# A change to a kernel

A Trainium2 kernel in raw Bass. Each change is traced through the code before it is run; then its result is given, and at the end why.

## The inputs

From the reference program:

~~~python
D_MODEL = 2048
BATCH = 1
SEQ = 512
DEPTH = 1
CHUNK = 64
D_RWKV = D_MODEL // 2
D_HGRN = D_MODEL - D_RWKV
RWKV_HEAD = 64
RWKV_HEADS = D_RWKV // RWKV_HEAD
DECAY_RANK = max(32, int(round(1.8 * D_RWKV ** 0.5 / 32)) * 32)
A_RANK = max(32, int(round(1.8 * D_RWKV ** 0.5 / 32)) * 32)
VRES_RANK = max(32, int(round(1.3 * D_RWKV ** 0.5 / 32)) * 32)
HGRN_EXPAND = 128
HGRN_HEADS = D_HGRN // HGRN_EXPAND
HGRN_HEAD_V = D_HGRN // HGRN_HEADS
RWKV_COLS = 4 * D_RWKV + DECAY_RANK + A_RANK
HGRN_COLS = 4 * D_HGRN
IN_COLS = RWKV_COLS + HGRN_COLS
ALPHA = (2 * DEPTH) ** 0.25
BETA = (8 * DEPTH) ** -0.25
LN_EPS = 1e-5
GN_EPS = 64e-5
RMS_EPS = 1e-5
LB_FLOOR = 1e-30
DEPTH_2 = 2
Q_BLOCK = 128
N_MIXERS = 2
EPS = 1e-6
A_HEADS = 16
A_NOPE = 128
A_ROPE = 64
A_QK = A_NOPE + A_ROPE
A_V = 128
A_Q_LORA = 512
A_KV_LORA = 512
A_WIDTH = A_HEADS * A_V
A_IN = A_Q_LORA + A_KV_LORA + A_ROPE + A_WIDTH
ROPE_THETA = 10000.0
B_HEADS = 8
B_HD = 128
B_V = 2 * B_HD
def setup_inputs(seed=0):
    out = dict(first_inputs(seed))
    for name, value in second_inputs(seed + 1).items():
        if name != "x":
            out[name + "_2"] = value
    return out
def setup_inputs(seed=0):
    import zlib
    import numpy as np
    out = dict(_drawn_inputs(seed))
    spreads = {}
    factors = {'w_decay_up': 8.0,
     'a0': 5.928,
     'k_k': 8.0,
     'k_a': 5.586,
     'ln_x_w': 5.898,
     'ln_x_b': 8.0,
     'g_norm_w': 4.612,
     'a_norm_2': 8.0,
     'a_q_norm_2': 8.0,
     'a_kv_norm_2': 8.0,
     'a_q_gain_2': 8.0,
     'a_k_gain_2': 8.0,
     'b_norm_2': 3.537,
     'b_q_gain_2': 6.818,
     'b_k_gain_2': 6.805,
     'b_lambda_q2_2': 11.087,
     'b_subln_2': 62.168,
     'b_lambda_k1_2': 4.473}
    for name, (base, spread) in spreads.items():
        noise = np.random.default_rng([zlib.crc32(name.encode()), seed]).standard_normal(out[name].shape)
        drawn = base * np.exp(spread * noise) if base else spread * noise
        out[name] = __import__('jax').numpy.asarray(drawn.astype(out[name].dtype))
    for name, factor in factors.items():
        out[name] = (out[name] * factor).astype(out[name].dtype)
    return out
~~~

## The kernel

This version passes the check below. Parts that the changes do not touch are left out, as marked.

~~~python
from contextlib import ExitStack
import numpy as np
import concourse.bass as bass
from concourse import mybir
ACT = mybir.ActivationFunctionType
ALU = mybir.AluOpType
AX = mybir.AxisListType
F32 = mybir.dt.float32
F32R = mybir.dt.float32r
I32 = mybir.dt.int32
P = 128
SEQ = 512
D_MODEL = 2048
KB = D_MODEL // P
TB = SEQ // P
# ... lines 16 to 18 left out
PAIRS = D_RWKV // P
# ... lines 20 to 22 left out
A_HEADS, A_NOPE, A_ROPE, A_LORA = 16, 128, 64, 512
# ... lines 24 to 65 left out
H_LEVELS = (64, 32, 16, 8, 4, 2, 1)
def constants():
    i = np.arange(P)
    ident = np.eye(P)
    blocks = (i[:, None] // 64 == i[None, :] // 64)
# ... lines 71 to 78 left out
    row = np.arange(7)[None, :] == 3 + 0 * i[:, None]
    halves = np.arange(4)[None, :] == i[:, None] // 64
    common = np.concatenate([ident, np.ones((P, P)), blocks, rot, inv_freq[i % 32][:, None],
                             np.tile(-slopes, (P, 1)), row, halves], 1)
    s, t = i[:, None] % 64, np.arange(64)[None, :]
    rwkv = [s < t, s <= t, (t % 2 == 1) & (s == t - 1), s == t]
    for m in LEVELS:
        rwkv.append((s // (2 * m) == t // (2 * m)) & ((s // m) % 2 == 1) & ((t // m) % 2 == 0))
# ... lines 87 to 96 stand in the diff
C_IDENT, C_ONES, C_BLOCKS, C_ROT, C_FREQ, C_SLOPE = 0, P, 2 * P, 3 * P, 4 * P, 4 * P + 1
C_ROW = C_SLOPE + B_HEADS
C_HALVES = C_ROW + 7
C_END = C_HALVES + 4
# ... lines 101 to 108 stand in the diff
        self.sem, self.order, self.at = sem, names.split(), 0
        self.n = len(self.order)
        assert len(set(self.order)) == self.n
    def done(self, name, turn=0):
        return turn * self.n + (self.order.index(name) + 2)
    def mark(self, name):
        assert self.order[self.at % self.n] == name, (self.order[self.at % self.n], name)
        self.at += 1
# ... lines 117 to 121 left out
    def after(self, turns=1):
        return turns * self.n + 1
T_LORA = 0
T_RWKV = T_LORA + 1
T_HGRN = T_RWKV + 4 * PAIRS
T_OUT1 = T_HGRN + 4 * H_HEADS
# ... lines 128 to 137 left out
    def take(self, name, cols, dtype=F32):
        t = self.nc.alloc_sbuf_tensor_at(name, [P, cols], dtype, offset=self.at)
        self.at += -(-4 * cols // 32) * 32
        assert self.at <= self.end, (name, self.at - self.end)
        return t
    def over(self, name, other_start, cols, dtype=F32):
        return self.nc.alloc_sbuf_tensor_at(name, [P, cols], dtype, offset=other_start)
def tokens(ap, width):
    return ap.rearrange("p (c t) -> p c t", t=width)
def spread(ap, n, width):
    return ap.unsqueeze(2).to_broadcast([ap.shape[0], n, width])
def repeat(ap, n):
    return ap.unsqueeze(1).to_broadcast([ap.shape[0], n, ap.shape[1]])
def halves(ap, m):
    v = ap.rearrange("p (x h m) -> p x h m", h=2, m=m)
    return v[:, :, 0, :], v[:, :, 1, :]
def build(nc, io):
    stack = ExitStack()
    with stack:
        sem = lambda name: stack.enter_context(nc.semaphore(name))
        steps_of = {"pe": [], "act": [], "dve": []}
        def steps(name, names):
            steps_of[name.split("_")[-1]].append(sem(name))
            return Steps(steps_of[name.split("_")[-1]][-1], names)
# ... lines 162 to 164 left out
        proj = [stack.enter_context(nc.psum_tensor(f"proj{b}", [P, 512], F32)) for b in range(4)]
        work = [stack.enter_context(nc.psum_tensor(f"work{b}", [P, 512], F32)) for b in range(4)]
# ... lines 167 to 183 left out
        ident = common[:, C_IDENT:C_IDENT + P]
# ... lines 185 to 189 left out
        xh, xl = ([tokens(x_parts[b // UNIT_KB][part][:, :], SEQ)[:, b % UNIT_KB] for b in range(KB)]
                  for part in range(2))
        mix_v = tokens(mix[:, :], SEQ)
# ... lines 193 to 205 left out
        tile_free = sem("tile_free")
# ... lines 207 to 220 left out
        def load_unit(sp, unit, slot, parts):
            sp.wait_ge(w_used, unit + 1)
            for dst, src in parts:
                sp.dma_start(dst, src).then_inc(w_loaded[slot], 16)
# ... lines 225 to 233 left out
        def split_weights(pool):
            def split(s, unit, turn, pieces=PIECES):
# ... lines 236 to 241 left out
                for q in range(pieces):
                    pool.wait_ge(hi_done, PIECES * unit + q + 1)
                    pool.tensor_tensor(part(lo_v, s, q), part(raw_v, s, q), part(hi_v, s, q).bitcast(F32),
                                       ALU.subtract).then_inc(w_split, 1)
# ... lines 246 to 263 left out
        def project(pe, unit, tile, bank, slot=0):
# ... lines 265 to 307 left out
        def load_constants(sp):
            def load(dst, src):
                sp.dma_start(dst, src).then_inc(consts_loaded, 16)
# ... lines 311 to 324 left out
        def start_pe(pe):
# ... lines 326 to 341 left out
            pe.transpose(work[0][:, 0:N1], rows1[0:N1, :], ident[0:N1, 0:N1]).then_inc(S1_PE.mark("par1"), 1)
            pe.transpose(work[1][:, 0:N2], rows2[0:N2, :], ident[0:N2, 0:N2]).then_inc(S1_PE.mark("par2"), 1)
            run(part)
            stage_end(pe, 1, [(S1_PE.sem, S1_PE.after())])
        def start_act(act):
            for n in range(KB):
                act.wait_ge(S1_PE.sem, S1_PE.done(f"x{n}"))
                act.activation(x_blocks(0, n), tokens(work[n % 4][:, :], P), ACT.Copy).then_inc(S1_ACT.mark(f"hi{n}"), 1)
            act.wait_ge(S1_PE.sem, S1_PE.done("par1"))
            act.activation(par1[:, 0:N1], work[0][:, 0:N1], ACT.Copy).then_inc(S1_ACT.mark("par1"), 1)
            act.wait_ge(S1_PE.sem, S1_PE.done("par2"))
            act.activation(par2[:, 0:N2], work[1][:, 0:N2], ACT.Copy).then_inc(S1_ACT.mark("par2"), 1)
            act.wait_ge(S1_ACT.sem, S1_ACT.done("par1"))
            act.activation(half1[:, 0:N1], par1[:, 0:N1], ACT.Copy, scale=0.5).then_inc(S1_ACT.mark("half1"), 1)
            act.wait_ge(S1_DVE.sem, S1_DVE.done("lb_d"))
            act.activation(lbt[:, 16:24], lbt[:, 8:16], ACT.Exp).then_inc(S1_ACT.mark("e_lb"), 1)
            act.wait_ge(S1_DVE.sem, S1_DVE.done("lb_rest"))
            act.activation(lbt[:, 56:64], lbt[:, 40:48], ACT.Ln, scale=2.0 ** 60).then_inc(S1_ACT.mark("l_floor"), 1)
            act.activation(lbs[:, 8:16], lbt[:, 48:56], ACT.Ln).then_inc(S1_ACT.mark("l_rest"), 1)
            stage_end(act, 1, [(S1_ACT.sem, S1_ACT.after())])
        def start_dve(dve):
            for n in range(KB):
                dve.wait_ge(S1_ACT.sem, S1_ACT.done(f"hi{n}"))
                dve.tensor_tensor(x_blocks(1, n), tokens(work[n % 4][:, :], P), x_blocks(0, n).bitcast(F32),
                                  ALU.subtract).then_inc(S1_DVE.mark(f"lo{n}"), 1)
# ... lines 367 to 371 left out
            dve.tensor_tensor(lbt[:, 8:16], logits, lbt[:, 0:8], ALU.subtract).then_inc(S1_DVE.mark("lb_d"), 1)
# ... lines 373 to 377 left out
            dve.tensor_tensor(lbt[:, 0:8], lbt[:, 32:40], lbt[:, 32:40], ALU.subtract).then_inc(S1_DVE.mark("lb"), 1)
# ... lines 379 to 386 left out
            dve.tensor_tensor(lbs[:, 16:24], lbs[:, 8:16], lbs[:, 0:8], ALU.subtract).then_inc(S1_DVE.mark("l_diff"), 1)
            stage_end(dve, 1, [(S1_DVE.sem, S1_DVE.after())])
        RSQRT = "half_bits guess rx rh rw rv ry sx sh out_"
        def rsqrt_steps(dve, steps, turn, scratch, y, w, out, tag=""):
            n = out.shape[1]
            x, h = (scratch[:, k * n:(k + 1) * n] for k in range(2))
            done = lambda ins, name: ins.then_inc(steps.mark(tag + name), 1)
# ... lines 394 to 468 left out
        HEADS = (slice(0, 64), slice(64, 128))
# ... lines 470 to 502 left out
        def rwkv_prep_pe(pe, p):
# ... lines 504 to 513 left out
            mm.then_inc(PR_PE.mark("ss"), 1)
# ... lines 515 to 521 left out
            mm.then_inc(PR_PE.mark("inv"), 1)
        def rwkv_within_pe(pe, p):
# ... lines 524 to 545 left out
            for m in LEVELS:
# ... lines 547 to 555 left out
                for c in range(NC_R):
                    for hs in HEADS:
                        _, odd = halves(tri_t[hs, c64(c)], m)
# ... lines 559 to 603 left out
        def rwkv_act(act):
            act.wait_ge(LORA_DVE.sem, LORA_DVE.done("zero_y"))
            tile_done(act, U_LORA + 1)
            act.activation(yt(0), proj[3][:, :], ACT.Copy).then_inc(tile_free, 1)
            act.wait_ge(LORA_DVE.sem, LORA_DVE.done("s"))
            act.activation(wa[0:RANK, :], wa[0:RANK, :], ACT.Tanh).then_inc(lora_tanh, 1)
            def take_tiles(p, tiles):
                for j in tiles:
                    tile_done(act, U_RWKV + 8 * p + 2 * j + 1)
                    act.activation(yt(j), proj[j][:, :], ACT.Copy).then_inc(tile_free, 1)
# ... lines 614 to 626 left out
        def rwkv_prep_act(act, p):
            need = lambda steps, name: act.wait_ge(steps.sem, steps.done(name, p))
            act.activation(lora_s[:, :], lora[:, bass.ds(p * P, P)], ACT.Copy).then_inc(PR_ACT.mark("lora"), 1)
            need(PR_PE, "lin")
            act.activation(a_gate, work[1][:, :], ACT.Tanh, bias=h1("a0", p), scale=0.5).then_inc(PR_ACT.mark("ta"), 1)
            act.activation(log_w, work[2][:, :], ACT.Tanh, bias=h1("w0", p), scale=0.5).then_inc(PR_ACT.mark("tw"), 1)
# ... lines 633 to 637 left out
            act.activation(e_inc, log_l, ACT.Exp).then_inc(PR_ACT.mark("einc"), 1)
            act.activation(e_neg, log_l, ACT.Exp, scale=-1.0).then_inc(PR_ACT.mark("eneg"), 1)
            yield
            need(PR_DVE, "Lx")
            act.activation(e_exc, e_exc, ACT.Exp).then_inc(PR_ACT.mark("eexc"), 1)
        def turn_heads(act, dst, bank):
            for q in range(2):
                for h in range(2):
                    ins = act.activation(dst.rearrange("p (b q d) -> p b q d", q=2, d=64)[HEADS[h], :, q],
# ... lines 647 to 649 left out
        def rwkv_within_act(act, p):
            need = lambda steps, name: act.wait_ge(steps.sem, steps.done(name, p))
            for name, dst, bank in (("Bs", b_t[:, :], 0), ("Vs", v_t[:, :], 3), ("Ks", k_t[:, :], 1)):
                need(RW_PE, name)
                turn_heads(act, dst, bank).then_inc(RW_ACT.mark(name), 1)
            need(RW_DVE, "s_z")
            act.activation(gate, sh[:, Z_], ACT.Tanh, scale=0.5).then_inc(RW_ACT.mark("tz"), 1)
# ... lines 657 to 675 left out
        def rwkv_dve(dve):
            for j in range(4):
                ins = dve.memset(y[:, j * Y0:j * Y0 + 1], 0.0)
            ins.then_inc(LORA_DVE.mark("zero_y"), 1)
            dve.wait_ge(tile_free, T_LORA + 1)
            dve.wait_ge(LORA_DVE.sem, LORA_DVE.done("zero_y"))
            dve.tensor_tensor(diff, y_prev(0), yt(0), ALU.subtract).then_inc(LORA_DVE.mark("d"), 1)
# ... lines 683 to 693 left out
        def shift(dve, p, j, steps, name):
            dve.wait_ge(tile_free, T_RWKV + 4 * p + j + 1)
            dve.wait_ge(steps.sem, steps.so_far(p))
            dve.tensor_tensor(diff, y_prev(j), yt(j), ALU.subtract).then_inc(steps.mark("d_" + name), 1)
# ... lines 698 to 701 left out
        def rwkv_prep_dve(dve, p):
            need = lambda steps, name: dve.wait_ge(steps.sem, steps.done(name, p))
            chain = lambda: dve.wait_ge(PR_DVE.sem, PR_DVE.so_far(p))
            done = lambda ins, name: ins.then_inc(PR_DVE.mark(name), 1)
# ... lines 706 to 726 left out
            done(dve.tensor_tensor_scan(log_l, c_rwkv[:, CR_RESET:CR_RESET + SEQ], log_w, 0.0, ALU.mult, ALU.add), "L")
# ... lines 728 to 736 left out
            done(dve.tensor_scalar(work[1][:, 16:24], work[1][:, 0:8], 1e-24, None, ALU.max), "ss")
# ... lines 738 to 744 left out
            done(dve.tensor_tensor(k_s[:, :], k_mod, e_neg, ALU.mult), "K")
# ... lines 746 to 760 left out
            done(dve.tensor_tensor(ar[:, :, 1, :], tokens(sh[:, R_], 64), tokens(e_inc, 64), ALU.mult), "R")
            yield
            yield from shift(dve, p, V_, PR_DVE, "v")
        def rwkv_within_dve(dve, p):
            need = lambda steps, name: dve.wait_ge(steps.sem, steps.done(name, p))
            chain = lambda: dve.wait_ge(RW_DVE.sem, RW_DVE.so_far(p))
            done = lambda ins, name: ins.then_inc(RW_DVE.mark(name), 1)
# ... lines 768 to 787 left out
            for n, m in enumerate(LEVELS):
                need(RW_PE, f"Y{m}")
                chain()
                done(dve.tensor_tensor(tokens(y_m, 64), tokens(work[0][:, :], 64),
                                       repeat(c_rwkv[:, CR_LEVEL + 64 * n:CR_LEVEL + 64 * (n + 1)], NC_R), ALU.mult),
# ... lines 793 to 797 left out
                _, odd = halves(tri_t, m)
                chain()
                done(dve.tensor_tensor(odd, odd, work[2][:, 0:SEQ // 2].rearrange("p (x m) -> p x m", m=m),
# ... lines 801 to 804 left out
        def rwkv_chunks_dve(dve, p, prep):
            need = lambda steps, name: dve.wait_ge(steps.sem, steps.done(name, p))
            chain = lambda: dve.wait_ge(RW_DVE.sem, RW_DVE.so_far(p))
            done = lambda ins, name: ins.then_inc(RW_DVE.mark(name), 1)
            need(RW_ACT, "Ks")
            for c in range(NC_R):
# ... lines 811 to 822 left out
                new = slice(((c + 1) % 2) * 64, ((c + 1) % 2) * 64 + 64)
# ... lines 824 to 834 left out
            done(dve.tensor_reduce(small[:, 24:32], tokens(work[3][:, :], 64), AX.X, ALU.add), "gmean")
            chain()
            done(dve.scalar_tensor_tensor(tokens(g_cen, 64), spread(small[:, 24:32], NC_R, 64), -1.0 / 64,
                                          tokens(work[3][:, :], 64), ALU.mult, ALU.add), "gcen")
            need(RW_ACT, "gsq")
            done(dve.tensor_reduce(small[:, 24:32], tokens(g_sq, 64), AX.X, ALU.add), "gvar")
# ... lines 841 to 844 left out
            done(dve.tensor_tensor(tokens(g_cen, 64), tokens(g_cen, 64), spread(small[:, 32:40], NC_R, 64), ALU.mult),
# ... lines 846 to 859 left out
        def out_half(pe, st_, i, j, h):
# ... lines 861 to 865 left out
            for k in range(UNIT_KB):
                b = h * UNIT_KB + k
                pe.wait_ge(st_.lo.sem, st_.lo.done(f"lo{b}"))
                mm = multiply(pe, proj[j % 4][:, :], hi_v[:, s, k], lo_v[:, s, k],
# ... lines 870 to 887 left out
        def out_split_act(act, st_, blocks):
            for k in blocks:
                act.activation(st_.o_hi[k], st_.source[:, k], ACT.Copy).then_inc(st_.hi.mark(f"hi{k}"), 1)
        def out_split_dve(dve, st_, blocks):
            for k in blocks:
                dve.wait_ge(st_.hi.sem, st_.hi.done(f"hi{k}"))
                dve.tensor_tensor(st_.o_lo[k], st_.source[:, k], st_.o_hi[k].bitcast(F32),
                                  ALU.subtract).then_inc(st_.lo.mark(f"lo{k}"), 1)
        FIRST, LAST = range(UNIT_KB), range(UNIT_KB, KB)
        def flat(ap):
            return ap.rearrange("p a t -> p (a t)")
        o_hi4 = tokens(nc.alloc_sbuf_tensor_at("o_hi4", [P, KB * SEQ], F32R, offset=stage_start)[:, :], SEQ)
        o_lo4 = tokens(nc.alloc_sbuf_tensor_at("o_lo4", [P, KB * SEQ], F32R, offset=o_start)[:, :], SEQ)
# ... lines 901 to 908 stand in the diff
                hg_steps.append(f"D{H_LEVELS[n + 1]}")
            hg_steps.append(f"Q{m} K{m}")
# ... lines 911 to 917 stand in the diff
        hy = a3.take("hy", 4 * SEQ)
        hyt = tokens(hy[:, :], SEQ)
        sig = a3.take("sig", 2 * SEQ)
# ... lines 921 to 927 stand in the diff
        kd_t = a3.take("kd_tok", SEQ)
# ... lines 929 to 934 stand in the diff
                yield from project(pe, U_HGRN + 8 * h + 2 * j, T_HGRN + 4 * h + j, j, U_HGRN + 2 * j)
        def hgrn_pe(pe):
            part = hgrn_project(pe, 1)
            for parts in hgrn_mix_pe(pe, 0, 14):
                run(part, 2 * parts)
            run(part)
            with pe.Fori(2, H_HEADS) as i:
                part = hgrn_project(pe, i)
                for parts in hgrn_mix_pe(pe, i - 1):
                    run(part, 2 * parts)
                run(part)
            part = out_first_halves(pe, OUT1)
            for parts in hgrn_mix_pe(pe, H_HEADS - 1):
                run(part, 2 * parts)
            run(part)
# ... lines 950 to 959 stand in the diff
            for c in range(TB):
                cs = slice(c * P, (c + 1) * P)
                mm = pe.matmul(work[3][:, cs], ht[2][:, cs], sig[:, cs], start=True, stop=True)
            mm.then_inc(HG_PE.mark("diag"), 1)
# ... lines 964 to 978 stand in the diff
            mm.then_inc(HG_PE.mark("KV"), 1)
            yield 2
            need(HG_DVE, "a1")
            for c in range(TB):
                cs = slice(c * P, (c + 1) * P)
                if c:
                    need(HG_DVE, f"S{c}")
                    pe.matmul(work[0][:, cs], hst[:, (c % 2) * P:(c % 2) * P + P], ht[5][:, cs],
                              start=True, stop=False)
                pe.matmul(work[0][:, cs], i_t[:, cs], att[:, cs], start=(c == 0), stop=True)\
                  .then_inc(HG_PE.mark(f"O{c}"), 1)
            yield 1
            need(HG_ACT, "osq")
            for b in range(TB):
                mm = pe.matmul(work[2][:, b:b + 1], ht[8][:, b * P:(b + 1) * P], ones[:, 0:1], start=True, stop=True)
            mm.then_inc(HG_PE.mark("ss"), 1)
            yield 2
            need(HG_DVE, "out_")
            for b in range(TB):
                mm = pe.transpose(work[3][:, b * P:(b + 1) * P], h_small[:, 4 + b:5 + b].to_broadcast([P, P]), ident)
            mm.then_inc(HG_PE.mark("inv"), 1)
        def hgrn_act(act):
            act.preload_act_table_set("natural_log_exp_and_others")
            act.dma_start(c_hgrn[:, :], io["c_hgrn"]).then_inc(hgrn_consts, 16)
# ... lines 1003 to 1009 stand in the diff
                take_tiles(i)
            hgrn_mix_act(act, H_HEADS - 1)
            OUT1.hi.marked_in_loop(UNIT_KB)
            stage_end(act, 3, [(HG_ACT.sem, HG_ACT.after(H_HEADS))])
        def hgrn_mix_act(act, h):
            need = lambda steps, name: act.wait_ge(steps.sem, steps.done(name, h))
            chain = lambda: act.wait_ge(HG_ACT.sem, HG_ACT.so_far(h))
            step = lambda name, out, in_, func, **kw: act.activation(out, in_, func, **kw)\
                .then_inc(HG_ACT.mark(name), 1)
            t = [x[:, :] for x in ht]
            lb_col = lambda n: lbs[:, bass.ds(8 * n + h, 1)]
            act.activation(flat(o_hi4[:, bass.ds(h, 1), :]), flat(mix_v[:, bass.ds(h, 1), :]), ACT.Copy)\
               .then_inc(OUT1.hi.sem, 1)
            need(HG_DVE, "clip")
            step("e", sig[:, :], sig[:, :], ACT.Exp, scale=-1.0)
            chain()
            step("l", sig[:, :], sig[:, :], ACT.Ln, bias=1.0)
            chain()
            step("s", sig[:, :], sig[:, :], ACT.Exp, scale=-1.0)
            act.wait_ge(tile_free, T_HGRN + 4 * h + HF + 1)
            step("af", t[0], hyt[:, HF], ACT.Abs)
            chain()
# ... lines 1032 to 1037 stand in the diff
            chain()
            step("e2", t[3], t[3], ACT.Exp, scale=-1.0)
            chain()
            step("l2", t[3], t[3], ACT.Ln, bias=1.0)
            need(HG_DVE, "b")
            step("eb", t[6], t[4], ACT.Exp)
            need(HG_DVE, "dl")
# ... lines 1045 to 1064 stand in the diff
            OUT1.lo.marked_in_loop(UNIT_KB)
            stage_end(dve, 3, [(HG_DVE.sem, HG_DVE.after(H_HEADS))])
        def hgrn_mix_dve(dve, h):
            need = lambda steps, name: dve.wait_ge(steps.sem, steps.done(name, h))
            chain = lambda: dve.wait_ge(HG_DVE.sem, HG_DVE.so_far(h))
            done = lambda ins, name: ins.then_inc(HG_DVE.mark(name), 1)
            t = [x[:, :] for x in ht]
            lb_col = lambda n: lbs[:, bass.ds(8 * n + h, 1)]
            dve.wait_ge(tile_free, T_HGRN + 4 * h + 2)
            chain()
            done(dve.tensor_scalar(sig[:, :], hy[:, 0:2 * SEQ], -40.0, None, ALU.max), "clip")
            dve.wait_ge(OUT1.hi.sem, h + 2)
            part = lambda v: flat(v[:, bass.ds(h, 1), :])
            dve.tensor_tensor(part(o_lo4), part(mix_v), part(o_hi4).bitcast(F32), ALU.subtract).then_inc(OUT1.lo.sem, 1)
            need(HG_ACT, "s")
            done(dve.tensor_tensor(sig[:, :], sig[:, :], hy[:, 0:2 * SEQ], ALU.mult), "qz")
# ... lines 1081 to 1087 stand in the diff
            chain()
            done(dve.tensor_tensor(t[1], t[1], t[3], ALU.add), "lf")
            chain()
            done(dve.tensor_tensor_scan(t[4], c_hgrn[:, CH_RESET:CH_RESET + SEQ], t[1], 0.0, ALU.mult, ALU.add), "b")
            need(HG_ACT, "eb")
            done(dve.tensor_tensor(t[5], sig[:, 0:SEQ], t[6], ALU.mult), "qh")
# ... lines 1094 to 1114 stand in the diff
                done(dve.tensor_tensor(odd, odd, masked[:, :].rearrange("p (x m) -> p x m", m=m), ALU.add), f"a{m}")
            differences(0)
            for n, m in enumerate(H_LEVELS):
                if n + 1 < len(H_LEVELS):
                    differences(n + 1)
# ... lines 1120 to 1134 stand in the diff
            need(HG_PE, "KV")
            for c in range(1, TB):
                new = hst[:, (c % 2) * P:(c % 2) * P + P]
                kv = work[1][:, (c - 1) * P:c * P]
                if c == 1:
                    done(dve.tensor_copy(new, kv), "S1")
                else:
                    chain()
                    if c == 3:
                        need(HG_PE, "O1")
                    done(dve.scalar_tensor_tensor(new, hst[:, ((c - 1) % 2) * P:((c - 1) % 2) * P + P],
                                                  t[6][:, c * P - 1:c * P], kv, ALU.mult, ALU.add), f"S{c}")
            need(HG_PE, "ss")
            done(dve.tensor_scalar(work[2][:, 16:20], work[2][:, 0:4], 1.0 / P, RMS_EPS, ALU.mult, ALU.add), "ms")
            rsqrt(dve, HG_DVE, h, work[2][:, 16:24], h_small[:, 0:4], h_small[:, 8:12], h_small[:, 4:8])
            need(HG_PE, "inv")
# ... lines 1151 to 1154 left out
        def token_sums(pe, bank, block, column):
            for b in range(TB):
                mm = pe.matmul(bank[:, bass.ds(column(b), 1)], block[:, b * P:(b + 1) * P], ones[:, 0:1],
                               start=True, stop=True)
            return mm
        STRIP = 32
        def strip(bank, row):
            return bank[row * STRIP:(row + 1) * STRIP, :]
        def row_sums(pe, bank, row, block, left=None, first=True, last=True):
            left = ones[:, 0:STRIP] if left is None else left
            return pe.matmul(strip(bank, row), left, block, start=first, stop=last)
        def rows_by_token(pe, bank, rows):
            pe.sem_inc(pe_waited, 1)
            for b in range(TB):
                mm = pe.transpose(bank[:, b * P:(b + 1) * P], rows[:, b * P:(b + 1) * P], ident)
            return mm
        def rows_in(bank, x, n):
            return bank[:, :].rearrange("p (b r z) -> p r b z", r=4, z=STRIP)[:, x:x + n, :, 0]
        def token_values(pe, bank, values):
            for b in range(TB):
                mm = pe.transpose(bank[:, b * P:(b + 1) * P], values[:, b:b + 1].to_broadcast([P, P]), ident)
# ... lines 1176 to 1179 left out
        res = tokens(a4.take("alpha_x_plus_y", KB * SEQ)[:, :], SEQ)
# ... lines 1181 to 1219 left out
        def out1_dve(dve):
# ... lines 1221 to 1225 left out
            def add_tile(i, j):
# ... lines 1227 to 1230 left out
                dve.scalar_tensor_tensor(res[:, c], res[:, c], ALPHA, proj[j % 4][:, :],
# ... lines 1232 to 1239 left out
                dve.tensor_tensor(d4[:, :], res[:, c], work[1][:, :], ALU.subtract).then_inc(d_made, 1)
# ... lines 1241 to 1289 left out
        MLA_BANK = lambda j: (j + 1) % 4
# ... lines 1291 to 1339 left out
        def lat_act(act):
            pos = io["positions_2"]
            act.dma_start(pos_i[:, :], pos.to_broadcast([P, SEQ])).then_inc(pos_loaded, 16)
            act.dma_start(pos_col_i[:, :], pos.rearrange("a (b t) -> t (a b)", t=P), allow_slow_non_contiguous=True)\
               .then_inc(pos_loaded, 16)
            for k in range(KB):
# ... lines 1346 to 1348 left out
                act.activation(xh[k], mix_v[:, k], ACT.Copy, scale=p2("a_norm", k)).then_inc(LN_ACT.mark(f"hi{k}"), 1)
# ... lines 1350 to 1354 left out
            act.activation(r_all[:, :], work[1][:, :], ACT.Copy).then_inc(LN_ACT.mark("rinv"), 1)
            def gate_tanhs(i):
                for j in range(4):
                    act.wait_ge(tile_free, T_GATE + 4 * i + j + 1)
                    act.activation(g_tanh[j % 2][:, :], g_raw[j % 2][:, :], ACT.Tanh, scale=0.5).then_inc(gate_tanh, 1)
# ... lines 1360 to 1370 left out
            act.activation(ss_rope[:, :], work[0][:, 0:TB], ACT.Copy).then_inc(POS_ACT.mark("ssp"), 1)
# ... lines 1372 to 1383 left out
        def latent_high(act, blocks):
            for k in blocks:
                act.wait_ge(LN2_DVE.sem, LN2_DVE.done(f"n{k}"))
                act.activation(lat_hi[:, k], normed(k), ACT.Copy).then_inc(LN2_ACT.mark(f"hi{k}"), 1)
        def lat_dve(dve):
            chain = lambda: dve.wait_ge(LN_DVE.sem, LN_DVE.so_far())
            done = lambda ins, name: ins.then_inc(LN_DVE.mark(name), 1)
# ... lines 1391 to 1394 left out
            done(dve.tensor_tensor(n_small[:, 16:20], md, md, ALU.mult), "mm")
# ... lines 1396 to 1434 left out
            done = lambda ins, name: ins.then_inc(POS.mark(name), 1)
# ... lines 1436 to 1467 left out
            def scaled(dst, unit, bank):
                tile_done(dve, unit)
                dve.tensor_tensor(dst, bank[:, :], r_all[:, :], ALU.mult).then_inc(tile_free, 1)
# ... lines 1471 to 1522 left out
        def latent_norm(dve, x, name):
            chain = lambda: dve.wait_ge(LN2_DVE.sem, LN2_DVE.so_far())
            done = lambda ins, step: ins.then_inc(LN2_DVE.mark(step), 1)
# ... lines 1526 to 1542 left out
        def lat_weights(sp):
            gates_at = 2 * A_LORA + A_ROPE
            out_weights(sp, GATES, a_w_in[:, gates_at:gates_at + D_MODEL])
            for h in range(2):
                slot = (U_KPE + h) % SLOTS
                src = a_w_in[h * 1024:(h + 1) * 1024, 2 * A_LORA:2 * A_LORA + A_ROPE]\
# ... lines 1549 to 1662 left out
        def mla_scale_pe(pe, p, part):
# ... lines 1664 to 1690 left out
            for h in range(2):
                token_values(pe, work[2 + h], m_small[:, 8 + 4 * h:12 + 4 * h]).then_inc(MA_PE.mark(f"inv{h}"), 1)
# ... lines 1693 to 1737 left out
        def rope_square(act, p):
            tile_done(act, U_MLA + 4 * p + 1)
            act.activation(m_sq[2][:, :], proj[MLA_BANK(2)][:, :], ACT.Square).then_inc(MA_ACT.mark("sq2"), 1)
        def mla_heads_act(act, p, split=lambda blocks: None):
# ... lines 1742 to 1747 left out
            act.activation(m_e[0][:, :], work[2][:, :], ACT.Copy).then_inc(MA_ACT.mark("rows"), 1)
            split(range(3, 4))
            def take_values(h):
                act.wait_ge(tile_free, T_MLA + 7 * p + 5 + h)
                tile_done(act, U_MLA + 4 * p + UNIT_OF[5 + h])
                act.activation(m_vr[h][:, :], proj[MLA_BANK(5 + h)][:, :], ACT.Copy).then_inc(tile_free, 1)
            take_values(0)
            high = lambda out, x, name: act.activation(out, x, ACT.Copy).then_inc(MA_ACT.mark(name), 1)
# ... lines 1756 to 1760 left out
            for h in range(2):
                need(MA_PE, f"vt{h}")
                act.activation(m_vt[h][:, :], work[h][:, :], ACT.Copy).then_inc(MA_ACT.mark(f"vt{h}"), 1)
# ... lines 1764 to 1770 left out
            for k in pipe:
                if k < HB:
                    need(MA_DVE, f"nb{k}")
                    act.activation(m_e[k % 2][:, :], m_sc[k % 2][:, :], ACT.Exp, bias=m_row[:, 2 + k % 2:3 + k % 2],
                                   scale=m_small[:, k:k + 1], accum_out=m_row[:, 4 + k % 2:5 + k % 2])\
# ... lines 1776 to 1792 left out
        def take_tile(dve, p, j):
# ... lines 1794 to 1800 left out
            if j == 2:
                dve.wait_ge(MA_ACT.sem, MA_ACT.done("sq2", p))
                ins = dve.tensor_scalar(dst, proj[MLA_BANK(j)][:, :], p2("q_rope"), None, ALU.mult)
            else:
                ins = dve.tensor_copy(dst, proj[MLA_BANK(j)][:, :])
            ins.then_inc(tile_free, 1)
# ... lines 1807 to 1809 left out
        def mla_heads_dve(dve, p, take_next, split=lambda blocks: None):
            need = lambda steps, name: dve.wait_ge(steps.sem, steps.done(name, p))
            chain = lambda: dve.wait_ge(MA_DVE.sem, MA_DVE.so_far(p))
            done = lambda ins, name: ins.then_inc(MA_DVE.mark(name), 1)
# ... lines 1814 to 1891 left out
        def add_tile(dve, st_, i, j, group=None):
# ... lines 1893 to 1896 left out
            dve.tensor_tensor(out, h, proj[j % 4][:, :], ALU.add).then_inc(tile_free, 1)
# ... lines 1898 to 1929 left out
        def norm_b_high(act, blocks):
            for k in blocks:
                act.activation(xh[k], mix_v[:, k], ACT.Copy, scale=p2("b_norm", k)).then_inc(NB_ACT.mark(f"hi{k}"), 1)
        def norm_b_low(dve, blocks):
            for k in blocks:
                dve.wait_ge(NB_ACT.sem, NB_ACT.done(f"hi{k}"))
                dve.scalar_tensor_tensor(xl[k], mix_v[:, k], p2("b_norm", k), xh[k].bitcast(F32),
                                         ALU.mult, ALU.subtract).then_inc(NB_DVE.mark(f"lo{k}"), 1)
# ... lines 1938 to 2014 left out
        def diff_pe(pe):
# ... lines 2016 to 2026 left out
            pe.wait_ge(DP_DVE.sem, DP_DVE.done("l2"))
# ... lines 2028 to 2044 left out
        def diff_scale_pe(pe, p, part):
# ... lines 2046 to 2062 left out
            for c in range(2):
                token_values(pe, work[2 + c], d_small[:, 8 + 4 * c:12 + 4 * c]).then_inc(DI_PE.mark(f"inv{c}"), 1)
# ... lines 2065 to 2107 left out
        def diff_act(act):
            pos = io["positions_2"]
            act.dma_start(d_pos_i[:, :], pos.to_broadcast([P, SEQ])).then_inc(dpos_loaded, 16)
# ... lines 2111 to 2113 left out
            act.activation(d_r[:, :], work[1][:, :], ACT.Copy).then_inc(NB_ACT.mark("rinv"), 1)
# ... lines 2115 to 2118 left out
            act.activation(lam[:, 2:4], work[2][:, 0:2], ACT.Exp).then_inc(DP_ACT.mark("lexp"), 1)
# ... lines 2120 to 2127 left out
        def diff_heads_act(act, p, before_scores=lambda: None):
# ... lines 2129 to 2134 left out
            act.activation(d_vt[:, 0:SEQ], work[2][:, :], ACT.Copy).then_inc(DI_ACT.mark("rows"), 1)
# ... lines 2136 to 2139 left out
            for c in range(2):
                act.activation(dq_hi[c][:, :], d_q[c][:, :], ACT.Copy).then_inc(DI_ACT.mark(f"hq{c}"), 1)
            def gate_tanh_of(x):
                act.wait_ge(tile_free, T_DIFF + 8 * p + 7 + x)
                act.activation(d_gt[:, :], d_gr[:, :], ACT.Tanh, scale=0.5).then_inc(DI_ACT.mark(f"t{x}"), 1)
            gate_tanh_of(0)
            for c in range(2):
                need(DI_DVE, f"k{c}")
                act.activation(dk_hi[c][:, :], d_k[c][:, :], ACT.Copy).then_inc(DI_ACT.mark(f"hk{c}"), 1)
            before_scores()
            gate_tanh_of(1)
            for k in dpipe:
                if k < TB:
                    for c, x in enumerate("ab"):
# ... lines 2154 to 2156 left out
                        act.activation(d_e[c][:, :], d_sc[c][:, :], ACT.Exp, bias=d_row[:, 2 + c:3 + c],
                                       scale=d_small[:, 4 * c + k:4 * c + k + 1], accum_out=d_row[:, 4 + c:5 + c])\
                           .then_inc(DI_ACT.mark(f"e{x}{k}"), 1)
                if 1 <= k <= TB:
# ... lines 2161 to 2163 left out
                    act.activation(d_pt[:, :], work[2][:, :], ACT.Copy).then_inc(DI_ACT.mark(f"pT{k - 1}"), 1)
                if k >= 2:
                    need(DI_PE, f"V{k - 2}")
                    act.activation(tokens(d_v[:, :], SEQ)[:, :, (k - 2) * P:(k - 1) * P], tokens(work[3][:, 0:256], P),
                                   ACT.Copy).then_inc(DI_ACT.mark(f"o{k - 2}"), 1)
            act.wait_ge(DI_ACT.sem, DI_ACT.so_far(p))
            for x in range(2):
                act.activation(d_sq[x][:, :], d_v[:, x * SEQ:(x + 1) * SEQ], ACT.Square).then_inc(DI_ACT.mark(f"osq{x}"), 1)
        def diff_dve(dve):
# ... lines 2173 to 2175 left out
            done = lambda ins, name: ins.then_inc(DP_DVE.mark(name), 1)
# ... lines 2177 to 2210 left out
        def diff_heads_dve(dve, p, before_scores=lambda: None):
            need = lambda steps, name: dve.wait_ge(steps.sem, steps.done(name, p))
            chain = lambda: dve.wait_ge(DI_DVE.sem, DI_DVE.so_far(p))
            done = lambda ins, name: ins.then_inc(DI_DVE.mark(name), 1)
            gate = lambda x: flat(mix2_v[:, bass.ds(2 * p + x, 1), :])
            rs, nsl = d_small[:, 0:16], d_small[:, 48:56]
            def take(j, dst):
                chain()
                tile_done(dve, U_DIFF + 16 * p + 2 * j + 1)
                dve.tensor_tensor(dst, proj[j % 4][:, :], d_r[:, :], ALU.mult).then_inc(tile_free, 1)
# ... lines 2221 to 2313 left out
        def out3_act(act):
            out_split_act(act, OUT3, LAST)
            with act.Fori(0, KB // 4) as i:
                for b in range(TB):
                    act.wait_ge(OT_PE.sem, OT_PE.done(f"t{b}", i))
                    cols = bass.ds(4 * P * i, 4 * P)
                    act.activation(y_tok_v[:, b, cols], work[b][:, :], ACT.Copy).then_inc(OT_ACT.mark(f"b{b}"), 1)
# ... lines 2321 to 2412 left out
~~~

## The check

Each version is built for the chip and then run in the instruction-level simulator with its race detector on. The run must end, and the outputs must be finite and agree with the reference within bounds. A version can fail by a data race, a semaphore race, a deadlock, NaN or inf, wrong values, a read of memory that it has not written, or a refusal by the build. The simulator fills memory that was never written with NaN and refuses most reads of bytes that still belong to an earlier tile.

## Change 1, to the kernel above

~~~diff
--- before.py
+++ after.py
@@ -87,10 +87,11 @@
     rwkv.append(np.tile(np.arange(SEQ) % CHUNK != 0, (P, 1)))
     rwkv = np.concatenate(rwkv, 1)
     s = i[:, None]
-    hgrn = [ident]
+    hgrn = [ident, ident[::-1]]
     for m in H_LEVELS:
         odd = np.array([c for c in range(P) if (c // m) % 2 == 1])[None, :]
-        hgrn.append((s // (2 * m) == odd // (2 * m)) & ((s // m) % 2 == 0))
+        level = (s // (2 * m) == odd // (2 * m)) & ((s // m) % 2 == 0)
+        hgrn += [level, level[::-1]]
     hgrn.append(np.tile(np.arange(SEQ) % P != 0, (P, 1)))
     hgrn = np.concatenate(hgrn, 1)
     return [np.ascontiguousarray(x, dtype=np.float32) for x in (common, rwkv, hgrn)]
@@ -101,8 +102,8 @@
 CR_AR, CR_PAIR, CR_EYE, CR_LEVEL = 0, 128, 192, 256
 CR_RESET = CR_LEVEL + 64 * len(LEVELS)
 CR_END = CR_RESET + SEQ
-CH_EYE, CH_LEVEL = 0, P
-CH_RESET = CH_LEVEL + 64 * len(H_LEVELS)
+CH_EYE, CH_LEVEL = 0, 2 * P
+CH_RESET = CH_LEVEL + P * len(H_LEVELS)
 CH_END = CH_RESET + SEQ
 class Steps:
     def __init__(self, sem, names):
@@ -901,8 +902,8 @@
         OUT1 = OutStage("out1", 4, U_OUT1, T_OUT1, mix_v, *([v[:, b] for b in range(KB)] for v in (o_hi4, o_lo4)))
         OUT1.o_hi_at = stage_start
         hl = lambda text: " ".join(text.format(m) for m in H_LEVELS)
-        HG_PE = steps("hg_pe", "kd it diag " + hl("L{0}") + " KV O0 O1 O2 O3 ss inv")
-        HG_ACT = steps("hg_act", "e l s af ef lf k dd e2 l2 eb ekd " + hl("E{0}") + " kd it o osq")
+        HG_PE = steps("hg_pe", "it kd diag " + hl("L{0}") + " KV O0 O1 O2 O3 ss inv")
+        HG_ACT = steps("hg_act", "e l s af ef lf it k dd e2 l2 eb ekd " + hl("E{0}").replace("E64", "E64 kd") + " o osq")
         hg_steps = ["clip qz ls lsn mx lf b qh dl kd D64"]
         for n, m in enumerate(H_LEVELS):
             if n + 1 < len(H_LEVELS):
@@ -911,7 +912,6 @@
             hg_steps.append("att" if n == 0 else "m{0} a{0}".format(H_LEVELS[n - 1]))
         hg_steps.append("m1 a1 S1 S2 S3 ms " + RSQRT + " o1 out")
         HG_DVE = steps("hg_dve", " ".join(hg_steps))
-        k_zeroed = sem("k_zeroed")
         hgrn_consts = sem("hgrn_consts")
         a3 = Arena(nc, stage_start + 4 * UNIT_KB * SEQ, nc.sbuf_usable_end)
         c_hgrn = a3.take("c_hgrn", CH_END)
@@ -921,7 +921,7 @@
         ht = [a3.take(f"hg_tmp{n}", SEQ) for n in range(10)]
         de = [a3.take(f"decay{n}", SEQ) for n in range(2)]
         qe = [a3.take(f"q_level{n}", SEQ // 2) for n in range(2)]
-        ke = [a3.take(f"k_level{n}", SEQ) for n in range(2)]
+        ke = [a3.take(f"k_level{n}", SEQ // 2) for n in range(2)]
         masked = a3.take("masked", SEQ // 2)
         att = a3.take("att", SEQ)
         i_t = a3.take("i_tok", SEQ)
@@ -929,6 +929,13 @@
         hst = a3.take("h_state", 2 * P)
         h_small = a3.take("h_small", 3 * 4)
         HQ, HZ, HF, HI = range(4)
+        def in_pairs(v):
+            return v.rearrange("p (g q t) -> p g q t", q=2, t=P)
+        def straight_and_back(v):
+            v = in_pairs(v)
+            return v[:, :, 0], v[:, :, 1, ::-1]
+        def blocks(v, m, h):
+            return v.rearrange("p g (x h m) -> p g x h m", h=2, m=m)[:, :, :, h]
         HGRN_COL = (0, 3 * D_HGRN, D_HGRN, 2 * D_HGRN)
         def hgrn_project(pe, h):
             for j in range(4):
@@ -950,10 +957,13 @@
             stage_end(pe, 3, [(HG_PE.sem, HG_PE.after(H_HEADS))])
         def hgrn_mix_pe(pe, h, before=12):
             need = lambda steps, name: pe.wait_ge(steps.sem, steps.done(name, h))
+            yield 2
             pe.wait_ge(HG_DVE.sem, HG_DVE.after(h))
-            yield before
-            need(HG_DVE, "kd")
-            for name, src, bank in (("kd", ht[9][:, :], 0), ("it", hyt[:, HI], 1)):
+            pe.wait_ge(tile_free, T_HGRN + 4 * h + HI + 1)
+            for name, src, bank in (("it", hyt[:, HI], 1), ("kd", ht[9][:, :], 2)):
+                if name == "kd":
+                    yield before - 2
+                    need(HG_DVE, "kd")
                 for c in range(TB):
                     mm = pe.transpose(work[bank][:, c * P:(c + 1) * P], src[:, c * P:(c + 1) * P], ident)
                 mm.then_inc(HG_PE.mark(name), 1)
@@ -964,15 +974,16 @@
             for n, m in enumerate(H_LEVELS):
                 yield 2
                 need(HG_DVE, f"K{m}")
+                if n == 0:
+                    need(HG_ACT, "kd")
                 if n == 1:
                     need(HG_DVE, "att")
                 if n >= 2:
                     need(HG_DVE, f"m{H_LEVELS[n - 2]}")
-                for c in range(TB):
-                    mm = pe.matmul(work[2 + n % 2][:, c * 64:(c + 1) * 64], ke[n % 2][:, c * P:(c + 1) * P],
-                                   qe[n % 2][:, c * 64:(c + 1) * 64], start=True, stop=True)
+                for g in range(TB // 2):
+                    gs = slice(g * P, (g + 1) * P)
+                    mm = pe.matmul(work[2 + n % 2][:, gs], ke[n % 2][:, gs], qe[n % 2][:, gs], start=True, stop=True)
                 mm.then_inc(HG_PE.mark(f"L{m}"), 1)
-            need(HG_ACT, "it")
             for c in range(TB - 1):
                 cs = slice(c * P, (c + 1) * P)
                 mm = pe.matmul(work[1][:, cs], kd_t[:, cs], i_t[:, cs], start=True, stop=True)
@@ -1003,7 +1014,12 @@
             def take_tiles(h):
                 for j in range(4):
                     tile_done(act, U_HGRN + 8 * h + 2 * j + 1)
-                    act.activation(hyt[:, j], proj[j][:, :], ACT.Copy).then_inc(tile_free, 1)
+                    if j == HI:
+                        for q, out in enumerate(straight_and_back(hyt[:, j])):
+                            ins = act.activation(out, in_pairs(proj[j][:, :])[:, :, q], ACT.Copy)
+                    else:
+                        ins = act.activation(hyt[:, j], proj[j][:, :], ACT.Copy)
+                    ins.then_inc(tile_free, 1)
             take_tiles(0)
             with act.Fori(1, H_HEADS) as i:
                 hgrn_mix_act(act, i - 1)
@@ -1032,6 +1048,8 @@
             step("ef", t[0], t[0], ACT.Exp, scale=-1.0)
             chain()
             step("lf", t[0], t[0], ACT.Ln, bias=1.0)
+            need(HG_PE, "it")
+            step("it", i_t[:, :], work[1][:, :], ACT.Copy)
             need(HG_DVE, "lsn")
             step("k", t[2], t[2], ACT.Exp, bias=lb_col(1))
             step("dd", t[3], t[1], ACT.Abs, bias=lb_col(2))
@@ -1045,20 +1063,18 @@
             step("ekd", t[7], t[7], ACT.Exp)
             for n, m in enumerate(H_LEVELS):
                 need(HG_DVE, f"D{m}")
-                step(f"E{m}", de[n % 2][:, :], de[n % 2][:, :], ACT.Exp)
-            need(HG_PE, "kd")
-            step("kd", kd_t[:, :], work[0][:, :], ACT.Copy)
-            need(HG_PE, "it")
-            step("it", i_t[:, :], work[1][:, :], ACT.Copy)
+                d_even, d_odd = halves(de[n % 2][:, :], m)
+                e_even, e_odd = halves(work[n % 2][:, :], m)
+                act.activation(e_odd, d_odd, ACT.Exp)
+                step(f"E{m}", e_even, d_even, ACT.Exp, scale=-1.0)
+                if n == 0:
+                    need(HG_PE, "kd")
+                    step("kd", kd_t[:, :], work[2][:, :], ACT.Copy)
             need(HG_PE, "O3")
             step("o", t[7], work[0][:, :], ACT.Copy)
             chain()
             step("osq", t[8], t[7], ACT.Square)
         def hgrn_dve(dve):
-            for n in range(2):
-                ins = dve.memset(ke[n][:, :], 0.0)
-            ins.then_inc(k_zeroed, 1)
-            dve.wait_ge(k_zeroed, 1)
             dve.wait_ge(hgrn_consts, 16)
             with dve.Fori(0, H_HEADS) as h:
                 hgrn_mix_dve(dve, h)
@@ -1081,7 +1097,9 @@
             need(HG_ACT, "lf")
             done(dve.scalar_tensor_tensor(t[1], hyt[:, HF], 0.0, t[0], ALU.min, ALU.subtract), "ls")
             chain()
-            done(dve.tensor_tensor(t[2], t[1], hyt[:, HF], ALU.subtract), "lsn")
+            for q, out in enumerate(straight_and_back(t[2])):
+                ins = dve.tensor_tensor(out, in_pairs(t[1])[:, :, q], in_pairs(hyt[:, HF])[:, :, q], ALU.subtract)
+            done(ins, "lsn")
             need(HG_ACT, "dd")
             done(dve.tensor_scalar(t[1], t[1], lb_col(1), lb_col(0), ALU.add, ALU.max), "mx")
             need(HG_ACT, "l2")
@@ -1094,21 +1112,21 @@
             ends = tokens(t[4], P)[:, :, P - 1:P].to_broadcast([P, TB, P])
             done(dve.tensor_tensor(tokens(t[7], P), ends, tokens(t[4], P), ALU.subtract), "dl")
             need(HG_ACT, "ekd")
-            done(dve.tensor_tensor(t[9], t[2], t[7], ALU.mult), "kd")
+            for q, left in enumerate(straight_and_back(t[7])):
+                ins = dve.tensor_tensor(in_pairs(t[9])[:, :, q], in_pairs(t[2])[:, :, q], left, ALU.mult)
+            done(ins, "kd")
             def differences(n):
                 m = H_LEVELS[n]
-                b_even, b_odd = halves(t[4], m)
-                d_even, d_odd = halves(de[n % 2][:, :], m)
-                ref = b_even[:, :, m - 1:m].to_broadcast([P, SEQ // (2 * m), m])
+                b = tokens(t[4], 2 * m)
                 chain()
-                dve.tensor_tensor(d_odd, b_odd, ref, ALU.subtract)
-                done(dve.tensor_tensor(d_even, ref, b_even, ALU.subtract), f"D{m}")
+                done(dve.tensor_tensor(tokens(de[n % 2][:, :], 2 * m), b,
+                                       b[:, :, m - 1:m].to_broadcast([P, SEQ // (2 * m), 2 * m]), ALU.subtract), f"D{m}")
             def add_level(n):
                 m = H_LEVELS[n]
                 need(HG_PE, f"L{m}")
                 chain()
-                done(dve.tensor_tensor(tokens(masked[:, :], 64), tokens(work[2 + n % 2][:, 0:SEQ // 2], 64),
-                                       repeat(c_hgrn[:, CH_LEVEL + 64 * n:CH_LEVEL + 64 * (n + 1)], TB), ALU.mult),
+                done(dve.tensor_tensor(tokens(masked[:, :], P), tokens(work[2 + n % 2][:, 0:SEQ // 2], P),
+                                       repeat(c_hgrn[:, CH_LEVEL + P * n:CH_LEVEL + P * (n + 1)], TB // 2), ALU.mult),
                      f"m{m}")
                 _, odd = halves(att[:, :], m)
                 chain()
@@ -1120,15 +1138,18 @@
                 need(HG_ACT, f"E{m}")
                 if n >= 2:
                     need(HG_PE, f"L{H_LEVELS[n - 2]}")
-                e_even, e_odd = halves(de[n % 2][:, :], m)
+                e_odd = halves(work[n % 2][:, :], m)[1]
                 q_odd = halves(sig[:, 0:SEQ], m)[1]
                 done(dve.tensor_tensor(qe[n % 2][:, :].rearrange("p (x m) -> p x m", m=m), q_odd, e_odd, ALU.mult),
                      f"Q{m}")
-                done(dve.tensor_tensor(halves(ke[n % 2][:, :], m)[0], halves(t[2], m)[0], e_even, ALU.mult), f"K{m}")
+                for q, e in enumerate(straight_and_back(work[n % 2][:, :])):
+                    ins = dve.tensor_tensor(blocks(tokens(ke[n % 2][:, :], P), m, q), blocks(in_pairs(t[2])[:, :, q], m, q),
+                                            blocks(e, m, q), ALU.mult)
+                done(ins, f"K{m}")
                 if n == 0:
                     need(HG_PE, "diag")
-                    done(dve.tensor_tensor(tokens(att[:, :], P), tokens(work[3][:, :], P),
-                                           repeat(c_hgrn[:, CH_EYE:CH_EYE + P], TB), ALU.mult), "att")
+                    done(dve.tensor_tensor(tokens(att[:, :], 2 * P), tokens(work[3][:, :], 2 * P),
+                                           repeat(c_hgrn[:, CH_EYE:CH_EYE + 2 * P], TB // 2), ALU.mult), "att")
                 else:
                     add_level(n - 1)
             add_level(len(H_LEVELS) - 1)
~~~

### Trace

1. The hunks in order.
 - constants: `hgrn` gains `ident[::-1]` and, per level, `level[::-1]`. `CH_LEVEL` becomes 256 and the level stride 128.
 - steps: HG_PE swaps to `it kd`. HG_ACT moves `it` after `lf` and `kd` after `E64`. `k_zeroed` goes.
 - `ke` halves to 256 columns.
 - helpers: `in_pairs`, `straight_and_back`, `blocks`.
 - PE: `it` into work[1] early, `kd` into work[2], two level matmuls per level, and `need(HG_ACT, "kd")` in place of `"it"`.
 - ACT: tile HI is written in two pieces. `it` moves. E goes to work[n%2] in two pieces.
 - DVE: the memsets go. `lsn`, `kd` and K are in two pieces, D in one. Masks are 128 wide per level.

2. Constant widths. The arrays are 128+128+7·128+512 = 1664 columns. CH_RESET = 256+896 = 1152 and CH_END = 1664. The concatenation order is eye, reversed eye, then (level, reversed) pairs, then reset. Level n is read at 256+128n, 128 wide. They agree.

3. Space. c_hgrn grows by 576·4 = 2304 B and ke shrinks by 2·256·4 = 2048 B, so the net is +256 B. The printed a3 total is about 55,872 B, but `stage_start` is not printed, so the margin cannot be formed. The growth is small.

4. Step orders. ACT marks run e l s af ef lf it k dd e2 l2 eb ekd E64 kd E32 … E1 o osq, and the `.replace` gives the same string. PE marks run it, kd, diag, L64…L1, KV. D, Q, K and m marks on DVE are unchanged. No `mark` assertion trips.

5. Token order in odd chunks. `straight_and_back(t[2])` puts original token 127−r of chunk 2g+1 at slot r, while both sources are straight. `k` is elementwise, so t[2] stays reversed there. `kd` multiplies t[2] as stored by t[7] reversed and writes t[9] as stored, so kd is reversed. HI is written reversed by `take_tiles`, so i_t has the same row order. KV sums over equal rows and is therefore unaffected.

6. Are the packed keys right? For q=1, h=1 and m=64 the reversed e index is 64+j, original 63−j, which lies in the even half. For m=1 the slots are 1, 3, …, original 126, 124, …, which are even. t[2] is already reversed, so the same h=1 slots hold the same tokens. ke h=0 takes chunk 2g and h=1 takes chunk 2g+1, so every one of 256 columns is written and the zero fill is not needed.

7. Level product. qe holds 64 odd queries per chunk, so `gs` = 128 columns is chunks 2g and 2g+1. Output row r is a key slot. The first 64 columns meet `level`, which is zero where r is in an odd block (the other chunk's keys). The second 64 meet `level[::-1]`, nonzero only where 127−r is in an even block, so r is in an odd block. Crossed products are multiplied by 0. Are they finite? b is a running sum of log decays, so b_odd−ref ≤ 0 and ref−b_even ≤ 0; both exponentials are at most 1. They are finite.

8. Diagonal and O. The diag output has reversed rows in odd chunks, and `repeat(eye 256, 2)` picks r+t=127 there. att and i_t share row order in `pe.matmul(work[0][:, cs], i_t[:, cs], att[:, cs]…)`. Values agree. D in one piece gives b−ref in both halves, and `scale=-1.0` on the even half restores the sign.

9. Operand legality. K has free dims [2, x, m], three, which fits the three 3-D patterns of tensor_tensor. Q and K read one PSUM input each (e) and one SBUF input. ACT writes fp32 to PSUM. Negative steps arise from `::-1`; the Trainium skill records a backward step as measured on VectorE reads. On a written operand, or on ScalarE, it does not say, though its step field allows a negative step and nothing printed refuses it.

10. Bank work[0]. E64, E16, E4 and E1 (n=0,2,4,6) are written by ACT. Can E16 overwrite while DVE still reads E64? E16 waits on D16. DVE issues D16 inside trip n=1, after Q64, K64 and att in trip 0. VectorE is strict FIFO, so D16's count comes after K64. A middle trip: E4 (n=4) waits on D4, issued in trip 3, after K16 of trip 2. The last: E1 waits on D1, issued in trip 5 after K4. O0 waits on `a1`, after K1. In the next head E64 follows `o` on ACT, the last reader of O. Closed by `need(HG_DVE, f"D{m}")`.

11. Bank work[1]. PE `it` waits `HG_DVE.after(h)`, so the S reads of the earlier head are over. ACT `it` reads, then E32 writes on the same engine, behind the `chain()` waits after `dd` and `e2`, which cover `it`. E8 waits on D8, after K32. KV comes after the `K1` wait, and K2 is earlier. The removed `need(HG_ACT, "it")` before KV is covered, because `kd` comes after `it` on HG_ACT and PE waits for `kd` at n=0.

12. Banks work[2] and work[3]. kd transposes wait on DVE `kd` of head h, after the earlier head's `ms` and rsqrt. L64 waits on ACT `kd`, which reads work[2]. L32 waits on `att`, which reads work[3]; L16 on `m64`. Concurrent ACT, DVE and PE accesses stay in different banks.

13. Other reuse. de: D16 overwrites de[0] after DVE's `need(E64)`, and the second piece's increment covers the first by ScalarE FIFO order. ke: level n≥2 waits on L of n−2, and a new head comes after `inv`. i_t: ACT `it` of head h+1 comes after `need(HG_PE, "O3")` of head h. hyt HI: `take_tiles(h+1)` follows ACT `it`, which waited for PE `it`. t[2]: `lsn` of the next head follows `inv`, which is after diag.

14. Is HI written before PE reads? PE waits `T_HGRN + 4 * h + HI + 1`, the fourth tile; the increment sits on the second piece, the first ahead of it in the FIFO.

15. Deadlock? PE now runs `run(part, 4)` of the next projection before waiting. Those parts need proj banks freed by `take_tiles(h)`, which ACT runs before `hgrn_mix_act(h)`. ACT `it` then needs only PE `it`. K64 needs E64, which ACT issues before its `kd` wait, and PE `kd` needs DVE `kd`, before the levels. For head 7 the parts belong to `out_first_halves` and may want `lo7`. That needs `clip` and ACT's o_hi copy, both ahead of ACT `it` and dependent only on head 6's PE work. No cycle. The weight-splitting lines are left out.

16. Parts before kd are still 2+(before−2) = before. Name `blocks`: other printed uses are parameters, so nothing printed is shadowed.

17. Weighing: no fault appears. The riskiest access is ACT's E into work[n%2], which DVE reads directly, closed by the D wait of step 10. What remains is the unseen space margin and builder handling of the reversed views. The forecast is that this passes.

Verdict before the run: it passes the check (chance of passing: 83 in 100).

### Result

The version passed the check. It also gave the right result on a Trainium2 chip.

## Why change 1 passed

A near version failed with a data race:

~~~text
PsumBankConflict: PSUM bank conflict (core 0): DVE READ(work0) and the earlier Activation WRITE(work0) both use PSUM bank 4, partitions 0-31, and nothing orders them: the earlier instruction is Activation instruction #326 and engine DVE is only synchronized with Activation instructions through #325.
Prior Instruction I-13094 : ACT Activation out=[dt.float32@work0_set:[[512, 128], [128, 4], [1, 64]]] in=[dt.float32@decay0_119_set:[[512, 128], [128, 4], [1, 64]], 0, -1, 0] func=ActivationFunctionType.Exp  update:S[hg_act]++1
[cut]
~~~

From that version to this one:

~~~diff
--- before.py
+++ after.py
@@ -904,5 +904,5 @@
         hl = lambda text: " ".join(text.format(m) for m in H_LEVELS)
         HG_PE = steps("hg_pe", "it kd diag " + hl("L{0}") + " KV O0 O1 O2 O3 ss inv")
-        HG_ACT = steps("hg_act", "e l s af ef lf it k dd e2 l2 eb ekd " + hl("F{0} E{0}").replace("E64", "E64 kd") + " o osq")
+        HG_ACT = steps("hg_act", "e l s af ef lf it k dd e2 l2 eb ekd " + hl("E{0}").replace("E64", "E64 kd") + " o osq")
         hg_steps = ["clip qz ls lsn mx lf b qh dl kd D64"]
         for n, m in enumerate(H_LEVELS):
@@ -1066,5 +1066,5 @@
                 d_even, d_odd = halves(de[n % 2][:, :], m)
                 e_even, e_odd = halves(work[n % 2][:, :], m)
-                step(f"F{m}", e_odd, d_odd, ACT.Exp)
+                act.activation(e_odd, d_odd, ACT.Exp)
                 step(f"E{m}", e_even, d_even, ACT.Exp, scale=-1.0)
                 if n == 0:
@@ -1136,5 +1136,5 @@
                 if n + 1 < len(H_LEVELS):
                     differences(n + 1)
-                need(HG_ACT, f"F{m}")
+                need(HG_ACT, f"E{m}")
                 if n >= 2:
                     need(HG_PE, f"L{H_LEVELS[n - 2]}")
@@ -1143,5 +1143,4 @@
                 done(dve.tensor_tensor(qe[n % 2][:, :].rearrange("p (x m) -> p x m", m=m), q_odd, e_odd, ALU.mult),
                      f"Q{m}")
-                need(HG_ACT, f"E{m}")
                 for q, e in enumerate(straight_and_back(work[n % 2][:, :])):
                     ins = dve.tensor_tensor(blocks(tokens(ke[n % 2][:, :], P), m, q), blocks(in_pairs(t[2])[:, :, q], m, q),
~~~

The change moves the level exponentials into PSUM: ScalarE writes `work[n % 2]` in two instructions, the odd half by `act.activation(e_odd, d_odd, ACT.Exp)` and then the even half by `step(f"E{m}", ...)`. VectorE reads the odd half for Q and then, for K, the even half, through pair views that are reversed in odd chunks.

The weak place is the read for Q. It needs only odd columns, but the skill's PSUM page has two engines collide per bank and 32-partition quadrant, at whatever columns. One wait, `need(HG_ACT, f"E{m}")` before Q, keeps it right. Only the second write increments, and ScalarE's queue is strict FIFO, so the mark covers both writes.

The near version marked the odd write `F{m}` and waited for E only before K. Its message names the `Exp` write of even 64-column blocks of `work0` (`[128, 4], [1, 64]`, scale -1), Activation instruction #326, against a VectorE read synchronised only through #325. With `F64` directly ahead of `E64`, the read is likely Q64's; the message cuts off before naming it.

The opposite direction holds too: E16 waits for D16, which VectorE issues after K64, and E8 waits for D8, issued after K32. The bank rule is in the skill page and in the message; the order is in the code.

The trace in hindsight. The forecast was right. One remark in step 16 is false: the other printed uses of `blocks` are not all parameters, since `constants()` has a local of that name. That is a separate scope, so the step's conclusion that nothing printed is shadowed stands. Recounted: 1664 columns, +2304 B less 2048 B, and 55,872 B all agree.

Step 10 treated the bank `work[0]`, with its D waits against overwriting. The write-before-read side of the same bank was closed only in passing: step 13 cites `need(E64)` and ScalarE's FIFO order, but for `de`, and step 17 names the D wait alone. That Q's odd-column read meets the even-column write in one bank was not said.

Step 3's margin and step 15's weight splitting rested on left-out lines. Step 9 left reversed writes and reversed ScalarE operands open. The pass and the chip run settle all three for this version.

To carry over. When a change moves a result into PSUM and writes it in several instructions, check that the reader on another engine is ordered against every write into that bank and 32-partition quadrant, by waiting for it or by the write waiting for the read, even if it reads only columns already written.
